# A change to a kernel

A Trainium2 kernel in raw Bass. Each change is traced through the code before it is run; then its result is given, and at the end why.

## The inputs

From the reference program:

~~~python
D_MODEL = 2048
BATCH = 1
SEQ = 256
DEPTH = 2
PLE_DIM = 256
N_MIXERS = 2
RET_HEADS = 8
RET_QK_DIM = D_MODEL // RET_HEADS
RET_V_DIM = 2 * D_MODEL // RET_HEADS
RET_PROJ = 2 * RET_HEADS * RET_QK_DIM + 2 * RET_HEADS * RET_V_DIM
RET_CHUNK = 128
ROPE_BASE = 10000.0
POOL_WIDTH = 2 * D_MODEL
POOL_WINDOWS = (2, 4, 8, 16)
POOL_GROUPS = len(POOL_WINDOWS)
POOL_GROUP_DIM = POOL_WIDTH // POOL_GROUPS
N_RET_LAYERS = (DEPTH + 1) // 2
N_POOL_LAYERS = DEPTH // 2
NORM_EPS = 1e-6
GN_EPS = 1e-5
kernel_name = "retnet_pool_interleaved_hybrid"
_drawn_inputs = setup_inputs
def setup_inputs(seed: int = 0) -> dict:
    key = jax.random.key(seed)
    ks = jax.random.split(key, 16)
    nrm = jax.random.normal
    f32 = jnp.float32
    x = nrm(ks[0], (BATCH, SEQ, D_MODEL), f32)
    p = nrm(ks[1], (DEPTH, BATCH, SEQ, PLE_DIM), f32)
    ret_norm = 1.0 + 0.02 * nrm(ks[2], (N_RET_LAYERS, D_MODEL), f32)
    ret_w_in = nrm(ks[3], (N_RET_LAYERS, D_MODEL, RET_PROJ), f32) * D_MODEL ** -0.5
    ret_w_out = nrm(ks[4], (N_RET_LAYERS, RET_HEADS * RET_V_DIM, D_MODEL), f32) * (RET_HEADS * RET_V_DIM) ** -0.5
    pool_norm = 1.0 + 0.02 * nrm(ks[5], (N_POOL_LAYERS, D_MODEL), f32)
    pool_w_in = nrm(ks[6], (N_POOL_LAYERS, D_MODEL, 2 * POOL_WIDTH), f32) * D_MODEL ** -0.5
    pool_w_group = nrm(ks[7], (N_POOL_LAYERS, POOL_GROUPS, POOL_GROUP_DIM, POOL_GROUP_DIM), f32) * POOL_GROUP_DIM ** -0.5
    pool_scale = 1.0 + 0.1 * nrm(ks[8], (N_POOL_LAYERS, POOL_WIDTH), f32)
    pool_w_out = nrm(ks[9], (N_POOL_LAYERS, POOL_WIDTH, D_MODEL), f32) * POOL_WIDTH ** -0.5
    ple_norm = 1.0 + 0.02 * nrm(ks[10], (DEPTH, D_MODEL), f32)
    ple_w_gate = nrm(ks[11], (DEPTH, D_MODEL, D_MODEL), f32) * D_MODEL ** -0.5
    ple_w_proj = nrm(ks[12], (DEPTH, PLE_DIM, D_MODEL), f32) * PLE_DIM ** -0.5
    final_norm = 1.0 + 0.02 * nrm(ks[13], (D_MODEL,), f32)
    return {"x": x, "p": p, "ret_norm": ret_norm, "ret_w_in": ret_w_in, "ret_w_out": ret_w_out,
            "pool_norm": pool_norm, "pool_w_in": pool_w_in, "pool_w_group": pool_w_group,
            "pool_scale": pool_scale, "pool_w_out": pool_w_out, "ple_norm": ple_norm,
            "ple_w_gate": ple_w_gate, "ple_w_proj": ple_w_proj, "final_norm": final_norm}
def setup_inputs(seed=0):
    import zlib
    import numpy as np
    out = dict(_drawn_inputs(seed))
    spreads = {}
    factors = {'ret_norm': 2.847, 'pool_norm': 5.36, 'ple_norm': 50.847, 'final_norm': 7.686}
    for name, (base, spread) in spreads.items():
        noise = np.random.default_rng([zlib.crc32(name.encode()), seed]).standard_normal(out[name].shape)
        drawn = base * np.exp(spread * noise) if base else spread * noise
        out[name] = __import__('jax').numpy.asarray(drawn.astype(out[name].dtype))
    for name, factor in factors.items():
        out[name] = (out[name] * factor).astype(out[name].dtype)
    return out
~~~

## The kernel

This version passes the check below. Parts that the changes do not touch are left out, as marked.

~~~python
from contextlib import ExitStack
import concourse.bass as bass
from concourse import mybir
F32 = mybir.dt.float32
F32R = mybir.dt.float32r
I32 = mybir.dt.int32
U16 = mybir.dt.uint16
ALU = mybir.AluOpType
ACT = mybir.ActivationFunctionType
AX = mybir.AxisListType
P = 128
D = 2048
TT = 2
SEQ = TT * P
COL = 512
NC = D // COL
KD = D // P
HEADS = 8
DK = D // HEADS
WINDOWS = (2, 4, 8, 16)
GROUPS = len(WINDOWS)
GDIM = 2 * D // GROUPS
KG = GDIM // P
# ... lines 24 to 26 left out
UNIT = 2
# ... lines 28 to 30 left out
KD_U = KD // UNIT
RO_U = COL // P // UNIT
PO_U = KG // UNIT
HEAD_U = 3 * KD_U + NC * RO_U
GROUP_U = 4 * KD_U + 2 * PO_U + NC * PO_U
EMB_U = NC
GATE_U = NC * KD_U
RET0 = 0
RET1 = 3 * KD_U
CLOSE_A = RET1 + (HEADS - 1) * HEAD_U
POOL0 = CLOSE_A + EMB_U + NC * RO_U + GATE_U
POOL1 = POOL0 + 4 * KD_U + 2 * PO_U
CLOSE_B = POOL1 + (GROUPS - 1) * GROUP_U
UNITS = CLOSE_B + EMB_U + NC * PO_U + GATE_U
PIECES = UNITS * UNIT // PIECE
STAGES = 5
MAGIC = 0x5F3759DF
NEWTON = 3
LAST = ((0, 0, COL, "C"), (1, 0, COL, "C"))
RS_STEPS = 3 + 3 * NEWTON
HEAD_STEPS = 3 + RS_STEPS
O_RET = (HEADS - 2) * NC
WARM = 18
PAD = WINDOWS[-1] // 2
WINDOW_STEPS = 5
U_FIRST = (KD_U + 3, 2 * KD_U + 3)
U_LATER = (2 * KD_U - 2, 3 * KD_U - 2)
# ... lines 58 to 71 stand in the diff
    def __init__(self, eng, sem):
        self.eng, self.sem, self.n, self.base = eng, sem, 0, 0
    def mark(self, ins):
        ins.then_inc(self.sem, 1)
        self.n += 1
    def wait(self):
        self.eng.wait_ge(self.sem, self.base + self.n)
def trunk(nc, stream, first0, first1, x, xT, pT, gains, pool_scale, final_gain, rope, decay, wider, counts, ident, out):
    with ExitStack() as ctx:
        def sb(name, shape, dt):
            return ctx.enter_context(nc.sbuf_tensor(name, shape, dt))
        def sem(name):
            return ctx.enter_context(nc.semaphore(name))
        idn = sb("idn", [P, P], F32)
        gain = sb("gain", [P, STAGES - 1, KD], F32)
        pscale = sb("pscale", [P, GROUPS * KG], F32)
# ... lines 88 to 99 left out
        sb("line_pad", [P, (-nc.sbuf_base % LINE) // 32 * 8], F32)
        w_raw = sb("w_raw", [P, RAW, PIECE * COL], F32)
        w_hi = sb("w_hi", [P, RING, UNIT * COL], F32R)
        w_lo = sb("w_lo", [P, RING, UNIT * COL], F32R)
        xa_hi = sb("xa_hi", [P, KD, SEQ], F32R)
        xa_lo = sb("xa_lo", [P, KD, SEQ], F32R)
        oT0 = nc.sbuf_base
        oT_hi = sb("oT_hi", [P, KG, SEQ], F32R)
        oT_lo = sb("oT_lo", [P, KG, SEQ], F32R)
        h = sb("h", [P, TT, D], F32)
        emb0 = nc.sbuf_base
        emb = sb("emb", [P, TT, D], F32)
        def turn_buffers(name, a, b, c):
            return (nc.alloc_sbuf_tensor_at("halves" + name, [P, TT, 2, COL], U16, offset=a),
                    nc.alloc_sbuf_tensor_at("halvesT" + name, [P, 2 * COL // P, SEQ], U16, offset=b),
# ... lines 115 to 122 stand in the diff
        arena0 = nc.sbuf_base
        assert arena0 % LINE == 0
        sb("arena", [P, ARENA_KB * 256], F32)
        def at(name, kb, shape, dt):
            return nc.alloc_sbuf_tensor_at(name, shape, dt, offset=arena0 + kb * 1024)
        ropec = at("ropec", 0, [P, TT, DK], F32)
        ropes = at("ropes", 4, [P, TT, DK], F32)
        dec = at("dec", 8, [P, HEADS, SEQ], F32)
        qk = at("qk", 16, [P, TT, COL], F32)
        qk2 = at("qk2", 20, [P, TT, COL], F32)
        pr = at("pr", 20, [P, SEQ + P], F32)
        pr_hi = at("pr_hi", 22, [P, SEQ + P], F32R)
        qkT_hi = at("qkT_hi", 24, [P, 4, SEQ], F32R)
        qkT_lo = at("qkT_lo", 28, [P, 4, SEQ], F32R)
# ... lines 137 to 139 left out
        first = nc.alloc_sbuf_tensor_at("first", [P, KD + UNIT * (SEQ + COL)], F32, offset=emb0 + 8192)
# ... lines 141 to 144 left out
            return slice(k0 * SEQ, k1 * SEQ)
        yn = at("yn", 40, [P, TT, COL], F32)
        pr_lo = at("pr_lo", 44, [P, SEQ + P], F32R)
        xb_hi = at("xb_hi", 0, [P, KD, SEQ], F32R)
        xb_lo = at("xb_lo", 16, [P, KD, SEQ], F32R)
        u = at("u", 0, [P, TT, COL], F32)
        uT = at("uT", 4, [P, 4, SEQ], F32)
        dT_hi = at("dT_hi", 8, [P, KG, SEQ], F32R)
        dT_lo = at("dT_lo", 16, [P, KG, SEQ], F32R)
        gm = at("gm", 24, [P, 2, TT, COL], F32)
        sums = [nc.alloc_sbuf_tensor_at(f"sums{i}", [P, 4, PAD + SEQ], F32,
                                        offset=arena0 + 32 * 1024 + i * 4 * (PAD + SEQ) * 4) for i in range(2)]
        d_tmp = sums[0][:, :, PAD:]
        wide = at("wide", 43, [P, GROUPS * (GROUPS - 1)], F32)
# ... lines 159 to 165 stand in the diff
        first_landed = [sem(f"first_landed{b}") for b in range(UNIT)]
        xT_landed = [sem(f"xT_landed{c}") for c in range(NC)]
        first_hi = sem("first_hi")
        first_lo = sem("first_lo")
        x0_hi = sem("x0_hi")
        x0_ready = sem("x0_ready")
        zero_ready = sem("zero_ready")
        gain_landed = sem("gain_landed")
        x_landed = [sem(f"x_landed{c}") for c in range(NC)]
        p_landed = sem("p_landed")
        rope_landed = sem("rope_landed")
        dec_landed = sem("dec_landed")
        idn_landed = sem("idn_landed")
        pscale_landed = sem("pscale_landed")
# ... lines 180 to 189 left out
        xT_ready = sem("xT_ready")
# ... lines 191 to 199 left out
        halvesT_landed = sem("halvesT_landed")
# ... lines 201 to 219 left out
        d_scaled = sem("d_scaled")
        d_hi_ready = sem("d_hi_ready")
        d_ready = sem("d_ready")
        psig_ready = sem("psig_ready")
        pg_ready = sem("pg_ready")
        m_ready = sem("m_ready")
        mT_done = sem("mT_done")
        mT_hi = sem("mT_hi")
        mT_ready = sem("mT_ready")
        fin_ready = sem("fin_ready")
        out_v = sem("out_v")
        out_a = sem("out_a")
        tile_done = sem("tile_done")
        z_tile = sem("z_tile")
# ... lines 234 to 239 stand in the diff
        @block.sync
        def _(sp):
            def x_chunk(c):
                sp.dma_start(h[:, :, c * COL:(c + 1) * COL],
                             x[:, c * COL:(c + 1) * COL].rearrange("(t p) d -> p t d", p=P)).then_inc(x_landed[c], 16)
            def piece(s):
                sp.dma_start(w_raw[:, s, :], stream[s, :, :]).then_inc(w_landed[s], 16)
            sp.dma_start(first[:, 0:KD + SEQ + COL], first0).then_inc(first_landed[0], 16)
            sp.dma_start(w_raw[:, 0, UNIT * COL:], stream[0, :, UNIT * COL:]).then_inc(w_landed[0], 16)
            def xT_part(c):
                cols = x_cols(4 * c, 4 * c + 4)
                sp.dma_start(xT_raw[:, cols], xT[:, cols]).then_inc(xT_landed[c], 16)
            rounds = stream.rearrange("(i s) p n -> i s p n", s=RAW)
            def next_round(i, s):
                sp.wait_ge(lo_ready, i * (2 * RAW) + (2 * s + 2 - 2 * RAW))
                sp.dma_start(w_raw[:, s, :], rounds[i, s, :, :]).then_inc(w_landed[s], 16)
            piece(1)
            xT_part(1)
            x_chunk(0)
            piece(2)
            x_chunk(1)
            piece(3)
            xT_part(2)
            x_chunk(2)
            next_round(1, 0)
            x_chunk(3)
            xT_part(3)
            next_round(1, 1)
            sp.dma_start(ropec[:], rope[0]).then_inc(rope_landed, 16)
# ... lines 269 to 296 stand in the diff
            sp.wait_ge(out_v, 3)
            sp.wait_ge(out_a, 3)
            sp.dma_start(out[P:, 0:2 * COL], emb[:, 1, 0:2 * COL]).then_inc(stored, 16)
            sp.wait_ge(out_v, 4)
            sp.dma_start(out[P:, 3 * COL:], emb[:, 1, 3 * COL:]).then_inc(stored, 16)
            sp.wait_ge(stored, 4 * 16)
        @block.gpsimd
        def _(pool):
            pool.wait_ge(xT_landed[NC - 1], 16)
            pool.dma_start(idn[:], ident).then_inc(idn_landed, 16)
            pool.dma_start(gain[:], gains).then_inc(gain_landed, 16)
            pool.dma_start(pscale[:], pool_scale).then_inc(pscale_landed, 16)
            pool.wait_ge(rope_landed, 32)
            pool.dma_start(dec[:], decay).then_inc(dec_landed, 16)
# ... lines 311 to 317 left out
        def _(pe):
# ... lines 319 to 325 left out
                    pe.matmul(acc[pair][t][:, 0:n], xh, wl, start=False, stop=False)
                    mm = pe.matmul(acc[pair][t][:, 0:n], xl, wh, start=False, stop=last and b == UNIT - 1)
                return mm
            def unit(u, base, pair, hi, lo, k0, first, last, seg=0):
                pe.wait_ge(lo_ready, base + (u + 1))
                for t in range(TT):
                    mm = products(t, (seg + u) % RING, pair, hi, lo, k0, first, last)
                mm.then_inc(unit_used, 1)
            def transpose4(src, tiles):
                for j in range(4):
                    for t in range(TT):
                        mm = pe.transpose(side[j // 2][:, (j % 2) * SEQ + t * P:(j % 2) * SEQ + (t + 1) * P],
                                          src(t)[:, tiles + j * P:tiles + (j + 1) * P], idn[:])
# ... lines 339 to 350 stand in the diff
                transpose4(lambda t: yn[:, t, :], 0).then_inc(yT_done, 1)
            def qk_transposes(hd):
                pe.wait_ge(qk_ready, hd + 1)
                transpose4(lambda t: qk[:, t, :], 0).then_inc(qkT_done, 1)
            def scores(hd):
                pe.wait_ge(qkT_ready, hd + 1)
                for keys, queries, o in ((slice(0, P), slice(0, SEQ), 0), (slice(P, SEQ), slice(P, SEQ), SEQ)):
                    for j in range(2):
                        st = side[0][:, o:o + queries.stop - queries.start]
                        kh, kl = qkT_hi[:, 2 + j, keys], qkT_lo[:, 2 + j, keys]
                        qh, ql = qkT_hi[:, j, queries], qkT_lo[:, j, queries]
                        pe.matmul(st, kh, qh, start=j == 0, stop=False)
                        pe.matmul(st, kh, ql, start=False, stop=False)
# ... lines 364 to 390 left out
            def first_head():
                first_units()
                for u, (pair, k) in enumerate(FIRST):
# ... lines 394 to 435 left out
            def group(g, base, first, seg):
                o = 0 if first else NC * PO_U
# ... lines 438 to 440 left out
                for k in range(KD_U):
                    if first and k % 2 == 0:
                        pe.wait_ge(xT_ready, NC + k // 2 + 1)
                    unit(k, base, "A", xa_hi, xa_lo, k * UNIT, k == 0, k == KD_U - 1, seg)
                    if first and k == 1:
                        h_transposes(2, NC - 1)
# ... lines 447 to 452 left out
                if not first:
                    pe.wait_ge(m_ready, n2)
                    pe.wait_ge(mT_ready, n2)
                    for c in range(NC):
# ... lines 457 to 462 left out
                        for k in range(PO_U):
                            unit(2 * KD_U + c * PO_U + k, base, "BACB"[c], oT_hi, oT_lo, k * UNIT, k == 0,
                                 k == PO_U - 1, seg)
# ... lines 466 to 479 left out
                for k in range(PO_U):
                    unit(4 * KD_U + o + k, base, "A", dT_hi, dT_lo, k * UNIT, k == 0, k == PO_U - 1, seg)
                if not first:
                    pe.wait_ge(o_read, g * NC + (O_RET + NC))
                for k in range(PO_U):
                    unit(4 * KD_U + PO_U + o + k, base, "B", dT_hi, dT_lo, k * UNIT, k == 0, k == PO_U - 1, seg)
            def close(layer, base, seg, ou):
                for c in range(EMB_U):
# ... lines 488 to 513 left out
                last = EMB_U + NC * ou + GATE_U
                if layer == 1:
                    last -= RING
                for u in range(EMB_U, last):
                    c, k = divmod(u - EMB_U, ou)
                    z, kz = divmod(u - EMB_U - NC * ou, KD_U)
                    if c < NC:
                        if k == 0 and c in (1, 2):
                            pe.wait_ge(e_read, z0 + c + 2)
                        if k == 0 and c == 3:
                            pe.wait_ge(h_ready, h0 + 1)
                        unit(u, base, "BACB"[c], oT_hi, oT_lo, k * UNIT, k == 0, k == ou - 1, seg)
                    else:
                        if kz == 0 and z < 3:
                            pe.wait_ge(h_ready, h0 + z + 2)
                        if kz == 0 and z == 3:
                            pe.wait_ge(z_read, z0 + 2)
                        if z == 0 and kz % 2 == 0:
                            pe.wait_ge(xT_ready, NC * (2 * layer) + kz // 2 + 1)
                        unit(u, base, "ACBC"[z], xb_hi, xb_lo, kz * UNIT, kz == 0, kz == KD_U - 1, seg)
# ... lines 534 to 539 stand in the diff
            first_head()
            with pe.Fori(1, HEADS) as hd:
                head(hd, hd * HEAD_U + (RET1 - HEAD_U))
            close(0, CLOSE_A, CLOSE_A % RING, RO_U)
            group(0, POOL0, True, POOL0 % RING)
            with pe.Fori(1, GROUPS) as g:
                group(g, g * GROUP_U + (POOL1 - GROUP_U), False, POOL1 % RING)
            close(1, CLOSE_B, CLOSE_B % RING, PO_U)
            for i, (t, a, n, pair) in enumerate(LAST):
                for k in range(KD_U - RING, KD_U):
                    if i == 0:
                        pe.wait_ge(lo_ready, UNITS - KD_U + k + 1)
                    mm = products(t, (UNITS - KD_U + k) % RING, pair, xb_hi, xb_lo, k * UNIT, False, k == KD_U - 1, a, n)
                mm.then_inc(tile_done, 1)
        @block.scalar
        def _(act):
# ... lines 556 to 564 left out
            def squares(stage, c):
                if stage * NC + c:
                    act.wait_ge(ssq_ready, stage * NC + c)
                if stage == 0:
                    act.wait_ge(x_landed[c], 16)
                for t in range(TT):
                    sq = act.activation(junk[:, t, :], h[:, t, c * COL:(c + 1) * COL],
                                        ACT.Square, accum_out=ssq[:, stage, t, c:c + 1])
                sq.then_inc(ssq_ready, 1)
            def stream_hi(stage, c):
                hi = xb_hi if stage % 2 else xa_hi
                if (stage, c) in BY_PE:
                    act.wait_ge(hT_done, BY_PE.index((stage, c)) + 1)
                for j in range(4):
# ... lines 579 to 585 stand in the diff
            def x0_hi_part(k):
                act.wait_ge(xT_landed[k // 4], 16)
                if k == UNIT:
                    act.wait_ge(x0_ready, UNIT)
                act.activation(xa_hi[:, k, :], xT_raw[:, x_cols(k, k + 1)], ACT.Copy, scale=gain0[:, k:k + 1]).then_inc(x0_hi, 1)
            def first_units_hi():
                for u in range(2):
                    for b in range(UNIT):
                        if u == 0:
                            act.wait_ge(first_landed[b], 16)
                        if u == 1 and b == 0:
                            act.wait_ge(w_landed[0], 16)
                        i = u * UNIT + b
                        act.copy(w_hi[:, u, b * COL:(b + 1) * COL], w_first[b] if u == 0 else w_raw[:, 0, i * COL:(i + 1) * COL]
                                 ).then_inc((first_hi, hi_ready)[b], 1)
            def v_hi_part(hd, done):
                act.wait_ge(unit_used, done)
                for t in range(TT):
                    act.activation(v_hi[:, t, :], acc["C"][t][:], ACT.Copy, scale=rs[:, 0, t:t + 1]).then_inc(v_hi_ready, 1)
            def pr_hi_part(hd):
                act.wait_ge(pr_whole, hd + 1)
                act.copy(pr_hi[:], pr[:]).then_inc(pr_hi_ready, 1)
            def halves_of(src, bufs):
# ... lines 609 to 627 stand in the diff
                act.wait_ge(qk_ready, hd + 1)
                halves_of(qk, in_emb)
            def qk_words(hd):
                act.wait_ge(yT_ready, hd)
                words_of(hd * 2 - 1, in_emb, words)
                act.wait_ge(words_ready, hd * 4)
                for b in range(2):
                    act.copy(qkT_hi[:, 2 * b:2 * b + 2, :], words[:, 2 * b:2 * b + 2, :]).then_inc(qkT_hi_ready, 1)
            def y_halves(hd):
                act.wait_ge(y_gated, hd + 1)
                halves_of(yn, in_emb)
            def y_words(hd):
                act.wait_ge(qkT_ready, hd + 1)
                words_of(hd * 2, in_emb, words)
# ... lines 642 to 677 left out
            def u_halves(n):
                act.wait_ge(u_ready, n + 1)
                halves_of(u, in_emb)
            def uT_part(n, turn):
                if not (isinstance(n, int) and n == 0):
                    act.wait_ge(d_scaled, n)
                words_of(turn, in_emb, uT)
            def m_halves(n, c):
                act.wait_ge(m_ready, n + 1)
                halves_of(gm[:, c, :, :], in_emb)
            def m_words(n, k0, c, turn):
                if c:
                    act.wait_ge(mT_ready, n)
                words_of(turn, in_emb, words)
                act.wait_ge(words_ready, turn * 2 + 2)
# ... lines 693 to 738 left out
                        qkT_hi_part(hd)
                    if u == (2 * KD_U + o if not first else 20):
                        pr_hi_part(hd)
                    if u == 2 * KD_U + 2:
                        if first:
                            act.wait_ge(rs_ready, 1)
                        v_hi_part(hd, base + 2 * KD_U)
            def group(g, base, first, seg, landings):
                o = 0 if first else NC * PO_U
                n2 = g * 2
                turn = POOL_TURNS if first else POOL_TURNS - 2 + g * 4
                turns = U_FIRST if first else U_LATER
                for u in range(4 * KD_U + 2 * PO_U + o):
                    split_hi(u, base, seg, landings)
# ... lines 753 to 761 stand in the diff
                    if not first and u == KD_U - 2:
                        m_words(n2 - 2, g * KG - KG, 0, turn)
                        m_halves(n2 - 1, 1)
                    if not first and u == 2 * KD_U - 3:
                        m_words(n2 - 1, g * KG - KG // 2, 1, turn + 1)
                    if u == KD_U + 2:
                        if first:
                            act.wait_ge(rs_ready, 3)
                        u_part(n2, "A", base + KD_U)
                    if u == 2 * KD_U + 2:
                        u_part(n2 + 1, "C", base + 2 * KD_U)
                    for i, at_u in enumerate(turns):
                        if u == at_u:
                            u_halves(n2 + i)
                        if u == at_u + LANDING:
                            uT_part(n2 + i, turn + (i if first else i + 2))
                        if u == at_u + LANDING + WINDOW_STEPS + 1:
# ... lines 779 to 783 left out
            def close(layer, base, ou):
                seg = base % (2 * RAW)
                turn0 = (TURNS, CLOSE_TURNS)[layer]
                for u in range(EMB_U + NC * ou + GATE_U):
                    split_hi(u, base, seg, landed(base))
                    if u == 3 and layer == 1:
                        m_hi_part(2 * GROUPS - 2, (GROUPS - 1) * KG, 0)
                    if u == 2 and layer == 0:
                        g_sigmoid(HEADS - 1, base)
                    if u == 5:
                        if layer == 0:
                            y_hi_part(HEADS - 1)
                        else:
                            m_hi_part(2 * GROUPS - 1, (GROUPS - 1) * KG + KG // 2, 1)
# ... lines 798 to 806 stand in the diff
                            if c == 0:
# ... lines 808 to 818 stand in the diff
            act.activation(warm[:], junk[:, 0, 0:1], ACT.Sigmoid)
            head(0, RET0, True, landed(0))
            with act.Fori(1, HEADS) as hd:
                head(hd, hd * HEAD_U + (RET1 - HEAD_U), False,
                     lambda u: hd * (HEAD_U // 8 * 16) + ((RET1 - HEAD_U + u) // 8 + 1) * 16)
            act.wait_ge(gain_landed, 16)
            close(0, CLOSE_A, RO_U)
            act.wait_ge(pscale_landed, 16)
            group(0, POOL0, True, POOL0 % 8, landed(POOL0))
            with act.Fori(1, GROUPS) as g:
                group(g, g * GROUP_U + (POOL1 - GROUP_U), False, POOL1 % 8,
                      lambda u: g * (GROUP_U // 8 * 16) + ((POOL1 - GROUP_U + u) // 8 + 1) * 16)
            close(1, CLOSE_B, PO_U)
# ... lines 832 to 858 left out
        def _(dve):
# ... lines 860 to 865 left out
            def rsqrt(dst, src, scale, eps):
                w = dst.shape[-1]
                nx, nt, ni = (a[:, 0:w] for a in (nx2, nt2, ni2))
                own.mark(dve.tensor_scalar(nx, src, scale, eps, ALU.mult, ALU.add))
# ... lines 870 to 872 left out
                own.mark(dve.tensor_scalar(dst.bitcast(I32), ni, -1, MAGIC, ALU.mult, ALU.add))
                own.wait()
                for i in range(NEWTON):
                    own.mark(dve.scalar_tensor_tensor(out=nt, in0=dst, scalar=-0.5, in1=nx, op0=ALU.mult, op1=ALU.mult))
                    own.wait()
                    own.mark(dve.tensor_tensor(nt, nt, dst, ALU.mult))
                    own.wait()
                    ins = dve.scalar_tensor_tensor(out=dst, in0=nt, scalar=1.5, in1=dst, op0=ALU.add, op1=ALU.mult)
                    if i < NEWTON - 1:
                        own.mark(ins)
                        own.wait()
                return ins
            def row_scale(stage):
                dve.wait_ge(ssq_ready, NC * (stage + 1))
                own.mark(dve.tensor_reduce(rstd[:], ssq[:, stage, :, :], AX.X, ALU.add))
                own.wait()
                rsqrt(rs[:, stage, :], rstd[:], 1.0 / D, NORM_EPS).then_inc(rs_ready, 1)
                dve.wait_ge(rs_ready, stage + 1)
            def stream_lo(stage, c):
                hi, lo = (xb_hi, xb_lo) if stage % 2 else (xa_hi, xa_lo)
                for j in range(4):
                    k = 4 * c + j
                    if j % 2 == 0:
# ... lines 896 to 902 stand in the diff
                ins.then_inc(xT_ready, 1)
            def x0_lo_part(k):
                dve.wait_ge(x0_hi, k + 1)
                dve.scalar_tensor_tensor(out=xa_lo[:, k, :], in0=x_first[k] if k < UNIT else xT_raw[:, x_cols(k, k + 1)], scalar=gain0[:, k:k + 1],
                                         in1=xa_hi[:, k, :].bitcast(F32), op0=ALU.mult, op1=ALU.subtract
                                         ).then_inc(x0_ready, 1)
            def first_units_lo():
                for u in range(2):
                    for b in range(UNIT):
                        if u == 0:
                            dve.wait_ge(first_landed[b], 16)
                            dve.tensor_scalar(xa_hi[:, b, :], x_first[b], gain0[:, b:b + 1], None, ALU.mult).then_inc(x0_hi, 1)
                            x0_lo_part(b)
# ... lines 916 to 921 left out
            def rotate(hd, done):
                dve.wait_ge(unit_used, done)
                for t in range(TT):
                    heads = acc["A"][t][:].rearrange("p (two d) -> p two d", d=DK)
                    dve.scalar_tensor_tensor(out=qk[:, t, :].rearrange("p (two d) -> p two d", d=DK), in0=heads,
# ... lines 927 to 929 left out
                    swapped = acc["A"][t][:].rearrange("p (h i two) -> p h i two", two=2, i=DK // 2)[:, :, :, ::-1]
                    ins = dve.scalar_tensor_tensor(
                        out=qk2[:, t, :].rearrange("p (h i two) -> p h i two", two=2, i=DK // 2), in0=swapped,
                        scalar=rs[:, 0, t:t + 1],
                        in1=ropes[:, t, :].rearrange("p (i two) -> p i two", two=2).unsqueeze(1)
# ... lines 935 to 1000 left out
            def window_step(g, n, i, turn):
                a, b = sums[(i + 1) % 2], sums[i % 2]
                core = slice(PAD, PAD + SEQ)
                if i == 0:
                    dve.wait_ge(words_ready, turn * 2 + 2)
# ... lines 1006 to 1083 left out
                            dve.wait_ge(dec_landed, 16)
                        decay_scores(hd)
                    if u == (2 * KD_U + o + 1 if not first else 21):
                        pr_lo_part(hd)
                    if u == 2 * KD_U + 2:
                        v_lo_part(hd)
                    if u == 2 * KD_U + o + 7:
                        normalise(hd)
            def group(g, base, first, seg):
                o = 0 if first else NC * PO_U
                n2 = g * 2
                turn = POOL_TURNS if first else POOL_TURNS - 2 + g * 4
                turns = U_FIRST if first else U_LATER
                for u in range(4 * KD_U + 2 * PO_U + o):
# ... lines 1098 to 1106 stand in the diff
                        for b in sums:
                            own.mark(dve.memset(b[:, :, 0:PAD], 0.0))
                    if not first and u == 2:
                        mix(n2 - 1, 1, "B", base)
                    if not first and u == KD_U - 2:
                        m_lo_part(n2 - 2, g * KG - KG, 0)
                    if not first and u == 2 * KD_U - 3:
                        m_lo_part(n2 - 1, g * KG - KG // 2, 1)
                    for c in range(NC):
                        if not first and u == 2 * KD_U + PO_U * (c + 1) + 2:
                            dve.wait_ge(unit_used, base + (2 * KD_U + PO_U * (c + 1)))
                            for t in range(TT):
                                hc = h[:, t, c * COL:(c + 1) * COL]
                                ins = dve.tensor_tensor(hc, acc["BACB"[c]][t][:], hc, ALU.add)
                            ins.then_inc(o_read, 1)
                    for i, at_u in enumerate(turns):
                        step = u - at_u - LANDING
                        if first and i == 0 and step == 0:
                            dve.wait_ge(inv_landed, 32)
                        if 0 <= step <= WINDOW_STEPS:
                            window_step(g, n2 + i, step, turn + (i if first else i + 2))
# ... lines 1128 to 1133 left out
                    if u == 4 * KD_U + o + PO_U + 2:
                        mix(n2, 0, "A", base + (4 * KD_U + o + PO_U))
            def close(layer, base, ou):
                seg = base % (2 * RAW)
                for u in range(EMB_U + NC * ou + GATE_U):
                    split_lo(u, base, seg)
                    if u == 3 and layer == 1:
                        m_lo_part(2 * GROUPS - 2, (GROUPS - 1) * KG, 0, True)
                    if u == 2:
                        if layer == 0:
                            gate_y(HEADS - 1)
                        else:
                            mix(2 * GROUPS - 1, 1, "B", base)
                    if u == 5:
                        if layer == 0:
                            y_lo_part(HEADS - 1, True)
                        else:
                            m_lo_part(2 * GROUPS - 1, (GROUPS - 1) * KG + KG // 2, 1, True)
                    for c in range(NC):
                        e = EMB_U + ou * (c + 1)
                        if u == e + 2:
                            dve.wait_ge(unit_used, base + e)
                            for t in range(TT):
# ... lines 1157 to 1163 stand in the diff
                            row_scale(2 * layer + 1)
                        if u == z + 2:
# ... lines 1166 to 1174 stand in the diff
                dve.wait_ge(h_ready, 3 * NC + c + 1)
                dve.tensor_tensor(emb[:, :, c * COL:(c + 1) * COL], h[:, :, c * COL:(c + 1) * COL],
                                  fgain[:, c * COL:(c + 1) * COL].unsqueeze(1).to_broadcast([P, TT, COL]), ALU.mult
                                  ).then_inc(fin_ready, 1)
            dve.memset(junk[:, 0, :], 0.0).then_inc(zero_ready, 1)
            head(0, RET0, True)
            start = own.n
            own.n = 0
            with dve.Fori(1, HEADS) as hd:
                own.base = hd * HEAD_STEPS + (start - HEAD_STEPS)
                head(hd, hd * HEAD_U + (RET1 - HEAD_U), False)
            assert own.n == HEAD_STEPS, own.n
            own.base, own.n = 0, start + (HEADS - 1) * HEAD_STEPS
            dve.wait_ge(gain_landed, 16)
            close(0, CLOSE_A, RO_U)
            dve.wait_ge(pscale_landed, 16)
            group(0, POOL0, True, POOL0 % 8)
            start, steps = own.n, 2 * WINDOW_STEPS
            own.n = 0
            with dve.Fori(1, GROUPS) as g:
                own.base = g * steps + (start - steps)
                group(g, g * GROUP_U + (POOL1 - GROUP_U), False, POOL1 % 8)
            assert own.n == steps, own.n
            own.base, own.n = 0, start + (GROUPS - 1) * steps
            close(1, CLOSE_B, PO_U)
# ... lines 1200 to 1271 left out
def _stream(ret_in, ret_out, pool_in, pool_group, pool_out, gate_w, proj_w):
# ... lines 1273 to 1299 left out
    for g in range(GROUPS):
        product(pool_in, KD, 0, (g * GDIM, COL))
        product(pool_in, KD, 0, (g * GDIM + COL, COL))
        if g:
            chunks(pool_out, KG, (g - 1) * KG)
        for c in range(2):
            product(pool_in, KD, 0, (2 * D + g * GDIM + c * COL, COL))
        for c in range(2):
            product(pool_group[g], KG, 0, (c * COL, COL))
    chunks(proj_w[1], KP, 0)
    chunks(pool_out, KG, (GROUPS - 1) * KG)
    chunks(gate_w[1], KD, 0)
    assert n[0] == UNITS
    return stream
def kernel(x, p, ret_norm, ret_w_in, ret_w_out, pool_norm, pool_w_in, pool_w_group, pool_scale, pool_w_out,
# ... lines 1315 to 1326 left out
    arrays = {
# ... lines 1328 to 1334 left out
        "pool_scale": a["pool_scale"][0].reshape(GROUPS * KG, P).T,
# ... lines 1336 to 1345 left out
~~~

## The check

Each version is built for the chip and then run in the instruction-level simulator with its race detector on. The run must end, and the outputs must be finite and agree with the reference within bounds. A version can fail by a data race, a semaphore race, a deadlock, NaN or inf, wrong values, a read of memory that it has not written, or a refusal by the build. The simulator fills memory that was never written with NaN and refuses most reads of bytes that still belong to an earlier tile. The race detector takes semaphore waits and drains, with what follows from them, as order. Queue order serves between TensorE's matmuls and transposes, except in the row-tile case below; on another engine it does not order a compute instruction's write after an earlier compute instruction's read, whatever the distance. It also counts as data races, when nothing orders them, two engines on one PSUM bank and 32-partition quadrant, reads included; two matmuls from different row tiles of one tiling mode into one bank and quadrant; and two Pool instructions in which different Q7 cores both read or both write the same 16 partitions, the cores being counted from each operand's start partition. A wait on an engine's compute instruction covers its earlier compute instructions. Most reads of SBUF or PSUM bytes last written under another tensor's name are refused, padding included.

## Change 1, to the kernel above

~~~diff
--- before.py
+++ after.py
@@ -58,14 +58,14 @@
 LANDING = 7
 TURNS = 2 * (HEADS - 1)
 Z0 = EMB_U + NC * RO_U
-H_TURNS = (tuple((2, c, Z0 + KD_U * (c + 1) + 3) for c in range(NC - 1)),
-           ())
-BY_PE = [(1, c) for c in range(0, NC)] + [(2, NC - 1)] + [(3, c) for c in range(NC)]
-JOIN = (None, 4, 6)
-AHEAD = 10
-LATE = Z0 + KD_U * (NC - 1) + 3 + JOIN[2] - (Z0 + GATE_U)
+Z1 = EMB_U + NC * PO_U
+H_TURNS = ((),
+           tuple((3, c, EMB_U + PO_U * (c + 1) + 3, join) for c, join in enumerate((Z1 - 3, Z1 + 1, Z1 + 4))))
+BY_PE = [(1, c) for c in range(NC)] + [(2, c) for c in range(0, NC)] + [(3, c) for c in range(NC - 1, NC)]
 POOL_TURNS = TURNS + len(H_TURNS[0])
 CLOSE_TURNS = POOL_TURNS + 4 * GROUPS - 2
+LATE = 3
+LAST_X = 4
 FIRST = [(p, k) for k in range(4) for p in "AC"] + [("A", k) for k in range(4, KD_U)] + [("C", k) for k in range(4, KD_U)]
 FIRST_X = {FIRST.index(("A", k)): k for k in range(1, KD_U)}
 class Steps:
@@ -115,8 +115,11 @@
                     nc.alloc_sbuf_tensor_at("words" + name, [P, COL // P, SEQ], F32, offset=c))
         in_emb = turn_buffers("_e", emb0, emb0 + 4096, emb0 + 8192)
         words = in_emb[2]
+        pT_hi0 = nc.sbuf_base
         pT_hi = sb("pT_hi", [P, 2, KP, SEQ], F32R)
+        pT_lo0 = nc.sbuf_base
         pT_lo = sb("pT_lo", [P, 2, KP, SEQ], F32R)
+        sig0 = nc.sbuf_base
         sig = sb("sig", [P, TT, COL], F32)
         p_raw = sig[:].rearrange("p t (k n) -> p t k n", n=SEQ)
         ARENA_KB = 48
@@ -159,7 +162,9 @@
         inv = at("inv", 44, [P, GROUPS, SEQ], F32)
         fgain = at("fgain", 32, [P, D], F32)
         half_oT = KG // 2 * SEQ * 4
-        in_close = (turn_buffers("_r", oT0 + half_oT, oT0 + KG * SEQ * 4 + half_oT, arena0 + 32 * 1024),)
+        in_close = (turn_buffers("_r", oT0 + half_oT, oT0 + KG * SEQ * 4 + half_oT, arena0 + 32 * 1024),
+                    [turn_buffers(f"_p{i}", halves_at, halvesT_at, sig0) for i, (halves_at, halvesT_at) in enumerate(
+                        ((arena0 + 40 * 1024, arena0 + 44 * 1024), (pT_hi0, pT_lo0)))])
         acc = {n: [ctx.enter_context(nc.psum_tensor(f"acc{n}{t}", [P, COL], F32)) for t in range(TT)] for n in "ABC"}
         side = [ctx.enter_context(nc.psum_tensor(f"side{b}", [P, COL], F32)) for b in range(2)]
         w_landed = [sem(f"w_landed{s}") for s in range(RAW)]
@@ -234,6 +239,7 @@
         ssq_tile = sem("ssq_tile")
         rs_tile = sem("rs_tile")
         fin_tile = sem("fin_tile")
+        second_landed = sem("second_landed")
         h_tile = sem("h_tile")
         dve_step = sem("dve_step")
         block = ctx.enter_context(nc.Block())
@@ -269,28 +275,27 @@
             sp.dma_start(ropes[:], rope[1]).then_inc(rope_landed, 16)
             next_round(1, 2)
             next_round(1, 3)
-            def transpose_halves(bufs):
+            def transpose_halves(bufs, landing):
                 for t in range(TT):
                     sp.dma_start_transpose(bufs[1][:, :, t * P:(t + 1) * P],
-                                           bufs[0][:, t, :, :].rearrange("p two n -> p (two n)")).then_inc(halvesT_landed, 16)
+                                           bufs[0][:, t, :, :].rearrange("p two n -> p (two n)")).then_inc(landing, 16)
             def pieces(u0, u1, loop, n, turns, bufs):
                 for q in range(u0 // 2, u1 // 2):
                     for j, u in enumerate(turns):
                         if u == 2 * q - u0:
                             sp.wait_ge(halves_ready, n + (2 * j + 2))
                             sp.sem_inc(turn_begun, 1)
-                            transpose_halves(bufs[j])
+                            transpose_halves(bufs[j], halvesT_landed if bufs[j] is not in_close[-1][-1] else second_landed)
                     next_round(loop + q // RAW, q % RAW)
             pieces(2 * 2 * RAW, RET1, 0, 0, (), ())
             with sp.Fori(1, HEADS) as hd:
                 pieces(RET1, RET1 + HEAD_U, (hd - 1) * (HEAD_U // (2 * RAW)), hd * 4 - 4, (12, 20), [in_emb] * 2)
-            turns = [at_u + AHEAD - at_u % 2 for _stage, _c, at_u in H_TURNS[0]]
-            pieces(CLOSE_A, POOL0, 0, 2 * TURNS, turns[:-1], [in_close[0]] * len(turns[:-1]))
-            pieces(POOL0, POOL1, 0, 2 * POOL_TURNS - 2, (turns[-1] - (POOL0 - CLOSE_A), 20, 28), [in_close[0], in_emb, in_emb])
+            pieces(CLOSE_A, POOL0, 0, 2 * TURNS, (), ())
+            pieces(POOL0, POOL1, 0, 2 * TURNS + 0, (20, 28), [in_emb] * 2)
             with sp.Fori(1, GROUPS) as g:
                 pieces(POOL1, POOL1 + GROUP_U, (g - 1) * (GROUP_U // (2 * RAW)), g * 8 + (2 * POOL_TURNS - 4), (10, 16, 22, 30),
                        [in_emb] * 4)
-            pieces(CLOSE_B, UNITS, 0, 0, (), ())
+            pieces(CLOSE_B, UNITS, 0, 2 * CLOSE_TURNS, [at_u + 9 for _stage, _c, at_u, _join in H_TURNS[1]], [in_close[1][c % 2] for c in range(3)])
             sp.wait_ge(out_v, 2)
             sp.wait_ge(out_a, 2)
             sp.dma_start(out[0:P, :], emb[:, 0, :]).then_inc(stored, 16)
@@ -339,12 +344,9 @@
                 return mm
             def h_transposes(stage, c):
                 pe.wait_ge(h_ready, NC * (stage - 1) + c + 1)
-                if stage == 1 and c > 0:
-                    pe.wait_ge(xT_ready, c)
-                if stage == 2:
-                    pe.wait_ge(xT_ready, NC)
-                if stage == 3:
-                    pe.wait_ge(xT_ready, NC * 2 + c)
+                i = BY_PE.index((stage, c))
+                if i:
+                    pe.wait_ge(xT_ready, NC * (BY_PE[i - 1][0] - 1) + BY_PE[i - 1][1] + 1)
                 transpose4(lambda t: h[:, t, :], c * COL).then_inc(hT_done, 1)
             def y_transposes(hd):
                 pe.wait_ge(y_gated, hd + 1)
@@ -534,6 +536,8 @@
                     for cc in range(NC):
                         if u == EMB_U + ou * (cc + 1) and (2 * layer + 1, cc) in BY_PE:
                             h_transposes(2 * layer + 1, cc)
+                        if (2, cc) in BY_PE and cc < NC - 1 and layer == 0 and u == EMB_U + NC * ou + KD_U * (cc + 1) + 1:
+                            h_transposes(2, cc)
             pe.wait_ge(zero_ready, 1)
             for _i in range(WARM):
                 pe.matmul(side[0][:], junk[:, 0, 0:P], junk[:, 0, :], start=True, stop=True)
@@ -579,7 +583,7 @@
                     k = 4 * c + j
                     src = side[j // 2][:, (j % 2) * SEQ:(j % 2 + 1) * SEQ]
                     if (stage, c) not in BY_PE:
-                        src = in_close[stage // 3][2][:, j, :]
+                        src = (in_close[0] if stage == 2 else in_close[1][0])[2][:, j, :]
                     cp = act.activation(hi[:, k, :], src, ACT.Copy, scale=gain[:, stage, k:k + 1])
                     if j % 2:
                         cp.then_inc(hT_hi, 1)
@@ -609,19 +613,23 @@
                 for t in range(TT):
                     act.copy(bufs[0][:, t, :, :], src[:, t, :].bitcast(U16).rearrange("p (n two) -> p two n", two=2)
                              ).then_inc(halves_ready, 1)
-            def words_of(n, bufs, dst):
-                act.wait_ge(halvesT_landed, n * (16 * TT) + 16 * TT)
+            def words_of(n, bufs, dst, apart=False):
+                if apart:
+                    act.wait_ge(second_landed, 16 * TT)
+                else:
+                    act.wait_ge(halvesT_landed, n * (16 * TT) + 16 * TT)
                 for i in range(2):
                     act.copy(dst[:].bitcast(U16).rearrange("p k (n two) -> p two k n", two=2)[:, i, :, :],
                              bufs[1][:, 4 * i:4 * i + 4, :]).then_inc(words_ready, 1)
             def h_halves(stage, c):
                 act.wait_ge(h_ready, NC * (stage - 1) + c + 1)
-                halves_of(h[:, :, c * COL:(c + 1) * COL], in_close[stage // 3])
+                halves_of(h[:, :, c * COL:(c + 1) * COL], in_close[0] if stage == 2 else in_close[1][c % 2])
             def h_words(stage, c, turn):
-                bufs = in_close[stage // 3]
+                bufs = in_close[0] if stage == 2 else in_close[1][c % 2]
                 if stage > 1 and c:
                     act.wait_ge(xT_ready, NC * (stage - 1) + c)
-                words_of(turn, bufs, bufs[2])
+                words_of(turn - (stage == 3 and c == 2), bufs, (in_close[0] if stage == 2 else in_close[1][0])[2],
+                         stage == 3 and c == 1)
                 act.wait_ge(words_ready, turn * 2 + 2)
                 stream_hi(stage, c)
             def qk_halves(hd):
@@ -753,9 +761,9 @@
                     if first and u == 2:
                         z_sigmoid(0, NC - 1, base)
                         finished(2 * NC - 1, 2)
-                    if first and u == LATE:
+                    if first and H_TURNS[0] and u == LATE:
                         h_words(2, NC - 2, POOL_TURNS - 1)
-                    if first and u == 4:
+                    if first and u == LAST_X:
                         stream_hi(2, NC - 1)
                     if not first and u == 0:
                         m_halves(n2 - 2, 0)
@@ -798,9 +806,9 @@
                     for c in range(NC):
                         if u == c + 3:
                             emb_out(layer, c, base)
-                        if u == EMB_U + NC * ou + 4 + c:
+                        if u == ((Z0 + 4, Z0 + 5, Z0 + 6, Z0 + 7), (Z1 - 7, Z1 - 2, Z1 + 2, Z1 + 7))[layer][c]:
                             finished(2 * layer * NC + c, 2 * layer + 1)
-                        if u == EMB_U + ou * (c + 1) + 3 and (2 * layer + 1, c) in BY_PE:
+                        if u == EMB_U + ou * (c + 1) + 3 and (2 * layer + 1, c) in BY_PE and not (H_TURNS[layer] and layer):
                             stream_hi(2 * layer + 1, c)
                         z = EMB_U + NC * ou + KD_U * (c + 1)
                         if u == z + 2:
@@ -808,11 +816,15 @@
                                 act.wait_ge(rs_ready, 2 * layer + 2)
                             z_sigmoid(layer, c, base + z)
                             finished((2 * layer + 1) * NC + c, 2 * layer + 2)
-                    for i, (stage, c, at_u) in enumerate(H_TURNS[layer]):
-                        if u == at_u + JOIN[stage]:
+                        if u == z + 4 and layer == 0 and (2, c) in BY_PE:
+                            stream_hi(2, c)
+                    for i, (stage, c, at_u, join) in enumerate(H_TURNS[layer]):
+                        if u == join:
                             h_words(stage, c, turn0 + i)
                         if u == at_u:
                             h_halves(stage, c)
+                    if H_TURNS[1] and layer == 1 and u == Z1 + 5:
+                        stream_hi(3, NC - 1)
             act.dma_start(first[:, KD + SEQ + COL:], first1).then_inc(first_landed[1], 16)
             act.dma_start(xT_raw[:, x_cols(2, 4)], xT[:, x_cols(2, 4)]).then_inc(xT_landed[0], 16)
             act.wait_ge(zero_ready, 1)
@@ -896,7 +908,7 @@
                         dve.wait_ge(hT_hi, 2 * (NC * (stage - 1) + c) + j // 2 + 1)
                     src = side[j // 2][:, (j % 2) * SEQ:(j % 2 + 1) * SEQ]
                     if (stage, c) not in BY_PE:
-                        src = in_close[stage // 3][2][:, j, :]
+                        src = (in_close[0] if stage == 2 else in_close[1][0])[2][:, j, :]
                     ins = dve.scalar_tensor_tensor(
                         out=lo[:, k, :], in0=src,
                         scalar=gain[:, stage, k:k + 1], in1=hi[:, k, :].bitcast(F32), op0=ALU.mult, op1=ALU.subtract)
@@ -1098,9 +1110,9 @@
                     split_lo(u, base, seg)
                     if first and u == 2:
                         add_gated(NC - 1)
-                    if first and u == LATE:
+                    if first and H_TURNS[0] and u == LATE:
                         stream_lo(2, NC - 2)
-                    if first and u == 4:
+                    if first and u == LAST_X:
                         stream_lo(2, NC - 1)
                         row_scale(2)
                         dve.wait_ge(xT_ready, 2 * NC)
@@ -1157,7 +1169,7 @@
                                 hc = h[:, t, c * COL:(c + 1) * COL]
                                 ins = dve.tensor_tensor(hc, acc["BACB"[c]][t][:], hc, ALU.add)
                             ins.then_inc(h_ready, 1)
-                        if u == e + 3 and (2 * layer + 1, c) in BY_PE:
+                        if u == e + 3 and (2 * layer + 1, c) in BY_PE and not (H_TURNS[layer] and layer):
                             stream_lo(2 * layer + 1, c)
                         z = EMB_U + NC * ou + KD_U * (c + 1)
                         if c == 0 and u == z + 1:
@@ -1166,9 +1178,13 @@
                             add_gated(layer * NC + c)
                             if layer == 1:
                                 final_gain_on(c)
-                    for stage, c, at_u in H_TURNS[layer]:
-                        if u == at_u + JOIN[stage]:
+                        if u == z + 4 and layer == 0 and (2, c) in BY_PE:
+                            stream_lo(2, c)
+                    for stage, c, at_u, join in H_TURNS[layer]:
+                        if u == join:
                             stream_lo(stage, c)
+                    if H_TURNS[1] and layer == 1 and u == Z1 + 5:
+                        stream_lo(3, NC - 1)
             def final_gain_on(c):
                 if c == 0:
                     dve.wait_ge(fgain_landed, 16)
~~~

### Trace

1. Hunks in order.
- Constants: `H_TURNS` gains a join field, layer 0 becomes empty and layer 1 gets three turns. `BY_PE` becomes (1,0..3), (2,0..3), (3,3). `LATE` and `LAST_X` are set.
- Buffers: records `pT_hi0`, `pT_lo0`, `sig0`. `in_close[1]` gets sets `_p0` (arena 40K, 44K, sig) and `_p1` (pT_hi, pT_lo, sig).
- New semaphore `second_landed`.
- SP: `transpose_halves` takes a semaphore; turn lists of close A, group 0 and close B change.
- PE: `h_transposes` waits on the previous `BY_PE` entry; three stage 2 transposes go into close A.
- ACT: source choice in `stream_hi`; `words_of` with `apart`; `h_halves` and `h_words` choose buffers; `LATE`/`LAST_X` guards; the `finished` schedule; stage 2 streams; (3,3) at Z1+5.
- DVE: matching changes in `stream_lo` and its callers.

2. Constants by hand. KD_U=8, RO_U=2, PO_U=4, HEAD_U=32, GROUP_U=56. CLOSE_A=248, POOL0=292, POOL1=332, CLOSE_B=500, UNITS=552. Z0=12, Z1=20. TURNS=14, POOL_TURNS=14, CLOSE_TURNS=28. Layer 1 turns are (3,0,11,17), (3,1,15,21), (3,2,19,24). All are below the 52 units of close B.

3. Do the halves counts match? The heads give 7*2*2=28. Group 0 on SP has n=28 and turns 20, 28, so it waits for 30 and 32. ACT's `U_FIRST` is (11,19), two turns. The later groups have n=g*8+24: 32, 40, 48, each adding 8, so the total is 56. Close B has n=56 and waits for 58, 60, 62. `halves_of` increments twice per turn. The counts agree.

4. Do the landing counts match? Before close B there are 28 turns of 32, which is 896. Turn c=0: `words_of(28)` waits 928. Turn c=1 is `apart`, waiting `second_landed` 32. Turn c=2: turn 30 minus 1 is 29, so 960. SP picks `second_landed` by identity with `in_close[-1][-1]`, which is `_p1`, used for j=1 only. `words_ready` counts by turn, 58, 60, 62, and all three turns increment it twice. Could c=2's DMAs fill the 928 wait? SP issues them after halves_ready 62, which ACT posts at u=19, after the 928 wait at u=17. They cannot. Turn 1 may be in flight beside turn 0, but it has its own semaphore, which is what the Trainium skill's DMA page asks for. All transposes are on the SP stream, so the two-stream corruption does not arise.

5. Does SP deadlock? The turn tests use 2q-500, and at_u+9 gives 20, 24, 28, all even. Taking `RAW` as 4 (units 0..7 per round, as `% 8` shows), piece q waits lo_ready 2q-6. Turn 0 follows the piece of units 18,19, which waits 512, local units to 11. Turn 1 follows 22,23: 516, to 15. Turn 2 follows 26,27: 520, to 19. ACT posts the halves at 11, 15, 19, and joins at 17, 21, 24. At each join the pieces ACT and DVE needed were issued before, and DVE can reach the lo count without the join. For turn 2, DVE must finish unit 19, before which only join 17 stands. No cycle.

6. PE in close B. Before unit 20 it waits xT_ready 9 (DVE u=17); before 22: 10 (DVE u=21); before 24: 11 (DVE u=24); before 26: 12 (DVE u=25). After unit 20 comes `h_transposes(3, 3)`, waiting h_ready 12, which DVE posts at e+2=22 after unit_used 520, units 0..19, already complete. DVE at 21 needs ACT's join at 21, which needs SP and xT_ready 9 (DVE u=17). Could `split_hi(22)` lack a ring slot? The ring depth is left out, but `LAST` and `last -= RING` cover `RING` units of the final product. A split of unit 24 while PE stands before 24 needs only units before 24 freed. Closed for any depth of 3 or more when PE stands after 20 and DVE needs 22.

7. hT_done and side banks. (3,3) has index 8, so ACT at u=25 waits 9. PE posts 4+4+1=9 in that order. `h_transposes(3,3)` waits xT_ready 8, already old, but also h_ready 12, which follows DVE's last `m_lo_part` at u=5. The side-bank reads of the last m are therefore before it, ACT's through the hi parts that DVE subtracts. For (2,0) PE waits xT_ready 4, for (2,1) 5, for (2,2) 6, for (2,3) 7: each is the preceding reader's completion. DVE's `stream_lo` waits `hT_hi`, so ACT's reads are covered too.

8. Close A stage 2. PE transposes after units 21, 29, 37, waiting h_ready 5, 6, 7. DVE adds at z+2 = 22, 30, 38 after `z_sigmoid` on units before 20, 28, 36, which are complete. Streams come at 24, 32, 40, inside 44 units. c=3 would be 48 and is handled in group 0: PE after k=1, ACT and DVE at `LAST_X`=4. PE before k=6 waits xT_ready 8; DVE at unit 4 does not need k=6. `xa_hi`/`xa_lo` are overwritten after the heads, since close A reads oT and xb. hT_done and the h_ready chain put PE past the heads.

9. Bytes of `_p0`. halves is 2*2*512*2=4096 at 40K, halvesT 8*256*2=4096 at 44K, words 4096 on sig. The 40K to 48K span overlays the end of `sums` (32K+8448), `wide` at 43K and `inv` at 44K. Does a DVE window read remain open? ACT's first write is at u=11 after h_ready 9, which DVE posts at close u=10, after every window step. SP's write follows halves_ready. `fgain` is 32K..40K, adjacent and not overlapping. `xb` ends at 32K. Closed.

10. Bytes of `_p1`. pT_hi and pT_lo are 2*2*256*4=4096 each. PE reads them in embed units 0..3 of close B. ACT writes at u=15 after h_ready 10, which rests on unit_used 512. SP writes pT_lo after halves_ready 60. Both are ordered, and neither pT name is read again.

11. Words on sig. The last sig reader is `gate_p` on DVE in the last group; ACT's words write at u=17 follows h_ready. All three turns read and write `in_close[1][0][2]`, so the name agrees. The rewrites at 21 and 24 wait xT_ready 9 and 10 in `h_words`, which cover DVE's and (through hT_hi) ACT's reads. `z_sigmoid` overwrites sig at u=30; ACT's rs_ready 4 wait follows `row_scale` at DVE 29, after `stream_lo(3,2)` and its reads. sig is then written anew before reading.

12. Reuse of `_p0` by c=2. ACT rewrites halves at 19, after 928 proved the DMA's reads done. SP rewrites halvesT after 62, which covers ACT's copies at 17.

13. `finished` in layer 1 at 13, 18, 22, 27: h_ready 9..12 arrive at DVE 10, 14, 18, 22. `row_scale(3)` at 29 needs ssq_ready 16, met after 27. The body of `finished` is left out. Layer 0's 16..19 equals the old schedule.

14. Any `turn_begun` waiters are in lines left out; the turn total changes from 14+1+... by the `TURNS` constants and cannot be traced further. The `stream_hi` guard `not (H_TURNS[layer] and layer)` removes the old (3,3) call, leaving one in each of ACT and DVE.

15. Forecast: no fault is visible. The riskiest new access is the words buffer on sig, rewritten each turn; `act.wait_ge(xT_ready, NC * (stage - 1) + c)` closes it. The remaining doubt is any unseen users of `turn_begun` and of the 40K to 48K region. A pass is expected.

Verdict before the run: it passes the check (chance of passing: 82 in 100).

### Result

The version passed the check.

## Why change 1 passed

A near version failed with a semaphore race:

~~~text
SemaphoreRace: Activation (I-5646) waits for semaphore $145 halvesT_landed >= 928, which can be met by SP (I-675) (incremented it to 912), SP (I-676) (incremented it to 928) and also by SP (I-683) (incremented it to 944), SP (I-684) (incremented it to 960): on hardware the wait may pass after either.
~~~

From that version to this one:

~~~diff
--- before.py
+++ after.py
@@ -240,4 +240,5 @@
         rs_tile = sem("rs_tile")
         fin_tile = sem("fin_tile")
+        second_landed = sem("second_landed")
         h_tile = sem("h_tile")
         dve_step = sem("dve_step")
@@ -275,8 +276,8 @@
             next_round(1, 2)
             next_round(1, 3)
-            def transpose_halves(bufs):
+            def transpose_halves(bufs, landing):
                 for t in range(TT):
                     sp.dma_start_transpose(bufs[1][:, :, t * P:(t + 1) * P],
-                                           bufs[0][:, t, :, :].rearrange("p two n -> p (two n)")).then_inc(halvesT_landed, 16)
+                                           bufs[0][:, t, :, :].rearrange("p two n -> p (two n)")).then_inc(landing, 16)
             def pieces(u0, u1, loop, n, turns, bufs):
                 for q in range(u0 // 2, u1 // 2):
@@ -285,5 +286,5 @@
                             sp.wait_ge(halves_ready, n + (2 * j + 2))
                             sp.sem_inc(turn_begun, 1)
-                            transpose_halves(bufs[j])
+                            transpose_halves(bufs[j], halvesT_landed if bufs[j] is not in_close[-1][-1] else second_landed)
                     next_round(loop + q // RAW, q % RAW)
             pieces(2 * 2 * RAW, RET1, 0, 0, (), ())
@@ -613,6 +614,9 @@
                     act.copy(bufs[0][:, t, :, :], src[:, t, :].bitcast(U16).rearrange("p (n two) -> p two n", two=2)
                              ).then_inc(halves_ready, 1)
-            def words_of(n, bufs, dst):
-                act.wait_ge(halvesT_landed, n * (16 * TT) + 16 * TT)
+            def words_of(n, bufs, dst, apart=False):
+                if apart:
+                    act.wait_ge(second_landed, 16 * TT)
+                else:
+                    act.wait_ge(halvesT_landed, n * (16 * TT) + 16 * TT)
                 for i in range(2):
                     act.copy(dst[:].bitcast(U16).rearrange("p k (n two) -> p two k n", two=2)[:, i, :, :],
@@ -625,5 +629,6 @@
                 if stage > 1 and c:
                     act.wait_ge(xT_ready, NC * (stage - 1) + c)
-                words_of(turn, bufs, bufs[2])
+                words_of(turn - (stage == 3 and c == 2), bufs, (in_close[0] if stage == 2 else in_close[1][0])[2],
+                         stage == 3 and c == 1)
                 act.wait_ge(words_ready, turn * 2 + 2)
                 stream_hi(stage, c)
~~~

The place most easily broken was the landing count in the last close. ACT posts turn 1's halves at u=15, before it waits for turn 0 at u=17, so SP may have both turns' transposes in flight.

In the near version both turns incremented `halvesT_landed`. Before the close it stands at 28 turns of 32, so 896. Turn 0 brings 912 and 928, turn 1 brings 944 and 960. The message lists these four increments against the wait for 928.

Here `halvesT_landed if bufs[j] is not in_close[-1][-1] else second_landed` moves turn 1 away, and `act.wait_ge(second_landed, 16 * TT)` waits for exactly its 32. Turn 2 returns to `halvesT_landed` with `turn - (stage == 3 and c == 2)`, so 29 and a wait for 960. SP issues it only after halves_ready 62, which ACT posts at u=19, past the wait for 928.

The deciding rule, that a wait must not be reachable by increments it did not count and that are ordered neither after the wait nor after the counted increments, is the one behind the message. The Trainium skill's DMA page agrees: two DMAs in flight on one semaphore can satisfy a wait before the first has fully landed, so each in-flight slot needs its own. Stale bytes from the near version on a chip: not run.

The trace in hindsight. The forecast was right, and step 4 decided it: turn 1 may be in flight beside turn 0, and turn 2 cannot be.

Step 14 is false in "the turn total changes": the old total was 14+3+14=31 and the new is 14+14+3=31. `POOL_TURNS` moves from 17 to 14.

Step 7 (reads of the side banks for m), step 11 (last reader of sig) and step 13 (`finished`) lean on bodies left out. Step 6 leans on a ring depth that is not printed. The pass settles the doubts over the 40K to 48K region and `turn_begun` for the simulator only.

To carry over. When a change lets a second DMA turn be issued before the wait for the first, check whether its increments are ordered after that wait or after the first turn's increments; if neither, a wait for the first turn alone needs such an order or separate semaphores, and with separate semaphores every later count on the shared one must drop the moved turn.
